# A change to a kernel

A Trainium2 kernel in raw Bass. Each change is traced through the code before it is run; then its result is given, and at the end why.

## The inputs

From the reference program:

~~~python
D_MODEL = 1024
BATCH = 1
SEQ = 1024
DEPTH = 2
N_MEM = 256
D_MAIN = D_MODEL
N_POOL_GROUPS = 4
POOL_WINDOWS = (2, 4, 8, 16)
POOL_GROUP = D_MAIN // N_POOL_GROUPS
FOX_HEADS = 16
FOX_HEAD_DIM = D_MAIN // FOX_HEADS
MEM_HEADS = 4
MEM_HEAD_DIM = 128
D_MEM = MEM_HEADS * MEM_HEAD_DIM
D_MIX = D_MAIN + D_MEM
D_IN = 2 * D_MIX
N_A = DEPTH // 2
N_B = DEPTH - N_A
Q_BLOCK = 128
ALPHA = (2 * DEPTH) ** 0.25
BETA = (8 * DEPTH) ** -0.25
LN_EPS = 1e-5
DEPTH_2 = 1
MIX_WIDTH = D_MODEL
GMLP_WIDTH = MIX_WIDTH // 2
RWKV_WIDTH = MIX_WIDTH - GMLP_WIDTH
HEAD_DIM = 64
GMLP_HEADS = GMLP_WIDTH // HEAD_DIM
RWKV_HEADS = RWKV_WIDTH // HEAD_DIM
CHUNK = 128
DECAY_LORA = 32
ICLR_LORA = 32
GATE_LORA = 96
RWKV_PROJ = 3 * RWKV_WIDTH + DECAY_LORA + ICLR_LORA + GATE_LORA
IN_WIDTH = 2 * GMLP_WIDTH + RWKV_PROJ
N_GROUPS = 4
EXPERTS_PER_GROUP = 8
N_EXPERTS = N_GROUPS * EXPERTS_PER_GROUP
TOP_K = 2
EXPERT_HIDDEN = 512
MOE_BLOCK = 128
RMS_EPS = 1e-6
GN_EPS = 64e-5
def setup_inputs(seed=0):
    out = dict(first_inputs(seed))
    for name, value in second_inputs(seed + 1).items():
        if name != "x":
            out[name + "_2"] = value
    return out
def setup_inputs(seed=0):
    import zlib
    import numpy as np
    out = dict(_drawn_inputs(seed))
    spreads = {}
    factors = {'mem': 2.888,
     'w_mem_kv': 2.747,
     'pool_scale': 3.359,
     'ada_b_2': 4.137,
     'norm1_g_2': 3.245,
     'gmlp_ln_w_2': 8.0,
     'gmlp_ln_b_2': 8.0,
     'gmlp_bs_2': 3.234,
     'rwkv_w2_2': 8.0,
     'rwkv_k_k_2': 21.809,
     'rwkv_k_a_2': 4.827,
     'rwkv_gn_w_2': 8.0,
     'rwkv_gn_b_2': 39.903,
     'norm2_g_2': 3.248,
     'router_group_b_2': 8.0,
     'router_expert_b_2': 25.15}
    for name, (base, spread) in spreads.items():
        noise = np.random.default_rng([zlib.crc32(name.encode()), seed]).standard_normal(out[name].shape)
        drawn = base * np.exp(spread * noise) if base else spread * noise
        out[name] = __import__('jax').numpy.asarray(drawn.astype(out[name].dtype))
    for name, factor in factors.items():
        out[name] = (out[name] * factor).astype(out[name].dtype)
    return out
~~~

## The kernel

This version passes the check below. Parts that the changes do not touch are left out, as marked.

~~~python
import math
from contextlib import ExitStack
import concourse.bass as bass
from concourse import mybir
F32 = mybir.dt.float32
F32R = mybir.dt.float32r
BF16 = mybir.dt.bfloat16
I32 = mybir.dt.int32
U32 = mybir.dt.uint32
ALU = mybir.AluOpType
ACT = mybir.ActivationFunctionType
X = mybir.AxisListType.X
P = 128
D = 1024
S = 1024
NT = S // P
ND = D // P
HALF = 512
NH = S // HALF
# ... lines 20 to 26 left out
MEM_HEADS = 4
MEM_SCALE = 128.0 ** -0.5
NY = ND + MEM_HEADS
GATE0 = NY
POOL_WINDOWS = (2, 4, 8, 16)
# ... lines 32 to 37 left out
        self.banks, self.full, self.free = banks, full, free
# ... lines 39 to 42 left out
        before = self.n - len(self.banks)
        return self.banks[self.at[key] % len(self.banks)], (before if before > 0 else None)
    def next(self):
        before = self.n + 1 - len(self.banks)
        return self.banks[self.n % len(self.banks)], (before if before > 0 else None)
    def nth(self, key):
        return self.at[key] + 1
# ... lines 50 to 53 left out
        self.sem, self.n = sem, 0
# ... lines 55 to 60 left out
        self.nc, self.ctx = nc, ctx
        self.of_stage = None
    def sem(self, name):
        if self.of_stage is None:
            return self.ctx.enter_context(self.nc.semaphore(name))
        self.of_stage.append(self.nc.alloc_semaphore(name=name))
        return self.of_stage[-1]
# ... lines 68 to 73 left out
    def sb(self, name, shape, dt=F32, ctx=None, **options):
        return (ctx or self.ctx).enter_context(self.nc.sbuf_tensor(name, shape, dt, **options))
# ... lines 76 to 78 left out
def keep_warm(nc, E, pe, ring, n):
    bank, free = ring.next()
    wait(pe, ring.free, free)
    for _ in range(n):
        nc.tensor.matmul(bank[:, 0:P], E.ident[:], E.ident[:], start=True, stop=True)
class SplitX:
    def __init__(self, nc, E, name):
        self.nc, self.E = nc, E
        self.hi_set = E.sem(name + "_x_hi_set")
    def round(self, act):
        for d in range(ND):
            self.nc.scalar.copy(self.E.x_hi[:, d, :], self.E.xT[:, d, :]).then_inc(self.hi_set, 1)
    def rest(self, dve):
        E = self.E
        for d in range(ND):
            dve.wait_ge(self.hi_set, d + 1)
            self.nc.vector.tensor_tensor(E.x_lo[:, d, :], E.xT[:, d, :], E.x_hi[:, d, :].bitcast(F32), ALU.subtract)
class SplitProducts:
    def __init__(self, nc, E, name, st, used):
        self.nc, self.E, self.used = nc, E, used
        self.slots = [E.sb(f"{name}_{i}", [P, ND, P], ctx=st) for i in range(2)]
# ... lines 100 to 122 stand in the diff
            last = self.nc.tensor.matmul(bank[:], lo[:, d, :], E.x_hi[:, d, cols], start=False, stop=(d == ND - 1))
        return last
def stage_constants(nc, E, A):
    with ExitStack() as st:
# ... lines 127 to 132 left out
        turned = Ring(E.banks[0:4], E.sem("turn_full"), E.sem("turn_free"))
        turned2 = Ring(E.banks[4:8], E.sem("turn2_full"), E.sem("turn2_free"))
# ... lines 135 to 138 left out
        with nc.Block() as block:
            @block.sync
            def _(sp):
                sp.dma_start(mem_rows[:], A["mem"].rearrange("o (m p) d -> p (o m) d", p=P)).then_inc(mem_landed, 16)
                xv = A["x"].rearrange("o (t p) d -> p (o t) d", p=P)
                sp.dma_start(x_rows[:, 0:4, :], xv[:, 0:4, :]).then_inc(x_landed, 16)
                sp.dma_start(x_rows[:, 4:8, :], xv[:, 4:8, :]).then_inc(x_landed2, 16)
                sp.dma_start(E.pool_scale[:], A["pool_scale_cols"]).then_inc(small_landed, 16)
                sp.dma_start(E.b_forget[:], A["b_forget"].rearrange("(h o) -> h o", o=1)).then_inc(small_landed, 16)
# ... lines 148 to 153 stand in the diff
                nc.gpsimd.memset(E.ident[:], 0.0).then_inc(id_set, 1)
                nc.gpsimd.memset(E.causal[:], 0.0).then_inc(id_set, 1)
                pool.wait_ge(id_set, 2)
                nc.gpsimd.affine_select(out=E.ident[:], in_=E.ident[:], compare_op=ALU.not_equal, fill=1.0, base=0,
                                        pattern=[[-1, P]], channel_multiplier=1).then_inc(id_set, 1)
                nc.gpsimd.affine_select(out=E.causal[:], in_=E.causal[:], compare_op=ALU.is_ge, fill=MASKED, base=0,
                                        pattern=[[-1, P]], channel_multiplier=1).then_inc(id_set, 1)
                for g, w in enumerate(POOL_WINDOWS):
                    nc.gpsimd.iota(E.icount[:, g, :], pattern=[[1, PAD]], base=1, channel_multiplier=0,
                                   allow_small_or_imprecise_dtypes=True).then_inc(const_set, 1)
# ... lines 164 to 189 left out
            def _(act):
                evacuate(act, nc.scalar.copy, turned, 0)
            @block.vector
            def _(dve):
                link = Chain(E.dve_chain)
                link.n = E.chain_n
                dve.wait_ge(const_set, len(POOL_WINDOWS))
                for g, w in enumerate(POOL_WINDOWS):
                    link(dve, nc.vector.tensor_scalar(E.icount[:, g, :], E.icount[:, g, :], float(w), None, ALU.min))
                link(dve, nc.vector.reciprocal(E.icount[:], E.icount[:]))
                link(dve, nc.vector.memset(E.ones[:], 1.0))
                link(dve, nc.vector.memset(E.eps_ln[:], LN_EPS))
                link(dve, nc.vector.memset(E.eps_rms[:], RMS_EPS))
                link(dve, nc.vector.memset(E.eps_gn[:], GN_EPS))
                evacuate(dve, nc.vector.tensor_copy, turned2, 1)
                E.chain_n = link.n
def stage_memory_kv(nc, E, A):
    with ExitStack() as st:
        halves, landed = E.kv_w, E.kv_landed
        ring = Ring(E.banks, E.sem("mkv_full"), E.sem("mkv_free"))
        split = SplitX(nc, E, "kv")
        with nc.Block() as block:
            @block.tensor
            def _(pe):
                pe.wait_ge(landed[0], 16)
# ... lines 215 to 220 left out
                pe.wait_ge(landed[1], 16)
# ... lines 222 to 228 left out
            def _(act):
                split.round(act)
                for h in range(MEM_HEADS):
                    act.wait_ge(ring.full, ring.nth(("k", h)))
                    nc.scalar.copy(E.mkT[:, h, :], ring.bank(("k", h))[:, 0:N_MEM])
# ... lines 234 to 239 stand in the diff
class MemoryAttention:
    def __init__(self, nc, E, layer, ringA, ringD, st):
        self.nc, self.E, self.ringA, self.ringD = nc, E, ringA, ringD
# ... lines 243 to 275 left out
        for hf in range(NH):
# ... lines 277 to 302 left out
        for hf in range(NH):
# ... lines 304 to 325 left out
def stage_layer0(nc, E, A):
    with ExitStack() as st:
# ... lines 328 to 334 left out
        ringA = Ring(E.banks[0:4], E.sem("l0A_full"), E.sem("l0A_free"))
        ringD = Ring(E.banks[4:8], E.sem("l0D_full"), E.sem("l0D_free"))
        pm_set = E.sem("pm_set")
        attn = MemoryAttention(nc, E, 0, ringA, ringD, st)
        win = A["w_in"][0].rearrange("(c p) n -> p c n", p=P)
        G = len(POOL_WINDOWS)
# ... lines 341 to 346 left out
        def used(eng, n):
            kind, c, _ = order[n]
            ring = ringD if kind in "uq" else ringA
            eng.wait_ge(ring.full, ring.nth((kind, n // 6, c, NH - 1)))
        split = SplitProducts(nc, E, "w0", st, used)
# ... lines 352 to 363 left out
        with nc.Block() as block:
            @block.tensor
            def _(pe):
                def project(g):
                    for kind, c, col in order[6 * g:6 * g + 6]:
                        n = 6 * g + (("u", "u", "g", "g", "q", "m").index(kind) + (c if kind in "ug" else 0))
                        ring = ringD if kind in "uq" else ringA
                        for hf in range(NH):
                            bank, free = ring.take((kind, g, c, hf))
                            wait(pe, ring.free, free)
                            split.project(pe, bank, n, hf).then_inc(ring.full, 1)
                keep_warm(nc, E, pe, ringD, 28)
                project(0)
                for g in range(G):
                    pe.wait_ge(ringD.free, ringD.nth(("q", g, 0, 1)))
                    attn.scores(pe, g, qT)
                    if g + 1 < G:
# ... lines 381 to 393 left out
# ... lines 394 to 405 stand in the diff
            @block.scalar
            def _(act):
                def gates(g):
                    for kind, c in (("g", 0), ("g", 1), ("m", 0)):
                        for hf in range(NH):
                            key = (kind, g, c, hf)
                            act.wait_ge(ringA.full, ringA.nth(key))
                            to = E.yT[:, 2 * pool_of[g] + c if kind == "g" else ND + g, :]
                            nc.scalar.activation(to[:, hf * HALF:(hf + 1) * HALF], ringA.bank(key)[:], ACT.Silu).then_inc(ringA.free, 1)
                gates(0)
                for g in range(G):
                    attn.exps(act, g)
                    if g + 1 < G:
                        gates(g + 1)
                    attn.evacuate(act, g)
            @block.vector
            def _(dve):
# ... lines 423 to 427 left out
                def pool_mean(g, c):
# ... lines 429 to 435 left out
                    if g > 0 and c == 0:
                        dve.wait_ge(ringD.full, ringD.nth(("mix", g - 1, 1, NH - 1)))
# ... lines 438 to 465 left out
        self.nc, self.E, self.ring, self.rows_set, self.to, self.scale, self.shift = nc, E, ring, rows_set, to, scale, shift
        self.rows = [E.sb(f"{name}_rows{i}", [P, D], ctx=st) for i in range(2)]
# ... lines 468 to 503 left out
def stage_out(nc, E, A, layer, rows_in, rows_out, modulate=False, whole=NY):
# ... lines 505 to 513 stand in the diff
        wo_hi_set, wo_split, y_hi_set, y_split = (E.sem(x + n) for x in ("wo_hi_set", "wo_split", "y_hi_set", "y_split"))
# ... lines 515 to 517 left out
        mv = E.sb("ln_mv" + n, [P, 2], ctx=st)
        dev = E.sb("ln_dev" + n, [P, 1], ctx=st)
        rstd = E.sb("ln_rstd" + n, [P, 1], ctx=st)
        NX = 2 if SPLIT else 3
# ... lines 522 to 529 stand in the diff
        norm = NormTurn(nc, E, "n1", ringA, st, rows_set, E.xT, E.mod[:, ND:2 * ND], E.mod[:, 0:ND]) if modulate else None
        with nc.Block() as block:
            @block.tensor
            def _(pe):
                def turn(t):
# ... lines 535 to 538 left out
                    for h in range(2):
                        bank, free = ringA.take(("t", t, h))
                        wait(pe, ringA.free, free)
                        for c in range(4):
                            last = nc.tensor.transpose(bank[:, c * P:(c + 1) * P], xs[t % NX][:, (4 * h + c) * P:(4 * h + c + 1) * P], E.ident[:])
                        last.then_inc(ringA.full, 1)
                keep_warm(nc, E, pe, ringD, 17)
                for t in range(NT):
                    banks = []
                    for hf in range(2):
                        bank, free = ringD.take(("y", t, hf))
                        wait(pe, ringD.free, free)
# ... lines 551 to 557 stand in the diff
                        if c == whole:
                            pe.wait_ge(y_split, t + 1)
# ... lines 560 to 566 stand in the diff
                                nc.tensor.matmul(banks[hf][:], hi, wo_lo[:, c, cols], start=False, stop=False)
# ... lines 568 to 573 stand in the diff
                turn(NT - 1)
                keep_warm(nc, E, pe, ringD, 10)
            @block.sync
            def _(sp):
                def load_x(t):
                    if t >= NX:
                        sp.wait_ge(stored[t % NX], 16 * (t // NX))
# ... lines 581 to 587 stand in the diff
                for t in range(NX):
# ... lines 589 to 594 left out
                if layer == 0:
# ... lines 596 to 601 stand in the diff
            def _(pool):
                for t in range(NT if SPLIT else 0):
                    cols = slice(t * P, (t + 1) * P)
                    if t >= 2:
                        pool.wait_ge(ringD.full, ringD.nth(("y", t - 2, 1)))
                    nc.gpsimd.tensor_copy(y_hi[t % 2][:], E.yT[:, whole:NY, cols]).then_inc(y_hi_set, 1)
                    pool.wait_ge(y_hi_set, t + 1)
                    nc.gpsimd.tensor_tensor(E.y_lo[:, whole:NY, cols], E.yT[:, whole:NY, cols], y_hi[t % 2][:].bitcast(F32),
                                            ALU.subtract).then_inc(y_split, 1)
            @block.scalar
            def _(act):
                for c in range(whole, NY):
                    if c % 2 == 0 or c == whole:
                        act.wait_ge(wo_landed[c // 2], 16)
                    nc.scalar.copy(wo_hi[:, c - whole, :], wo[:, c, :]).then_inc(wo_hi_set, 1)
                def evacuate(t):
# ... lines 618 to 620 left out
                    for h in range(2):
                        act.wait_ge(ringA.full, ringA.nth(("t", t, h)))
                        nc.scalar.copy(E.x_hi[:, 4 * h:4 * h + 4, t * P:(t + 1) * P],
                                       ringA.bank(("t", t, h)).rearrange("p (c n) -> p c n", c=4)).then_inc(x_hi_set, 1)
                for t in range(NT):
                    act.wait_ge(var_set, t + 1)
                    nc.scalar.activation(dev[:], mv[:, 1:2], ACT.Sqrt, bias=E.eps_ln[:]).then_inc(dev_set, 1)
# ... lines 628 to 633 left out
            def _(dve):
                link = Chain(E.dve_chain)
                link.n = E.chain_n
                def rest(t):
                    for h in range(2):
                        to = (slice(0, P), slice(4 * h, 4 * h + 4), slice(t * P, (t + 1) * P))
                        dve.wait_ge(x_hi_set, 2 * t + h + 1)
# ... lines 641 to 668 left out
class Forget:
    def __init__(self, nc, E, A, ring, room, st):
        self.nc, self.E, self.A, self.ring = nc, E, A, ring
# ... lines 672 to 675 left out
        self.landed, self.stored = E.sem("wf_landed"), E.sem("cum_stored")
        self.set = {x: E.sem(f"f_{x}_set") for x in ("hi", "split", "logit", "abs", "exp", "log", "ncum")}
    def load(self, sp):
        wf = self.A["w_kv_shared"].rearrange("(c p) n -> p c n", p=P)[:, :, 2 * D:2 * D + FOX_HEADS]
        sp.dma_start(self.wf[:], wf).then_inc(self.landed, 16)
# ... lines 681 to 683 left out
    def split(self, pool):
        nc = self.nc
        pool.wait_ge(self.landed, 16)
        nc.gpsimd.tensor_copy(self.wf_hi[:], self.wf[:]).then_inc(self.set["hi"], 1)
        pool.wait_ge(self.set["hi"], 1)
        nc.gpsimd.tensor_tensor(self.wf_lo[:], self.wf[:], self.wf_hi[:].bitcast(F32), ALU.subtract).then_inc(self.set["split"], 1)
    def logits(self, pe):
        nc, E = self.nc, self.E
        pe.wait_ge(self.set["split"], 1)
        for hf in range(NH):
# ... lines 694 to 711 left out
        for hf in range(NH):
# ... lines 713 to 723 left out
def stage_fox(nc, E, A):
    NP = FOX_HEADS // 2
    STEPS = NP * NT
    HQ = 2 * P
    with ExitStack() as st:
# ... lines 729 to 738 left out
        pT_hi, pT_lo = ([E.sb(f"fox_pT_{x}{j}", [P, NT, HQ], F32R, ctx=st) for j in range(2)] for x in ("hi", "lo"))
        y_lo = E.sb("fox_y_lo", [P, HQ], ctx=st)
# ... lines 741 to 746 left out
        ringP = Ring(E.banks[6:7], E.sem("foxP_full"), E.sem("foxP_free"))
# ... lines 748 to 750 left out
        win = A["w_in"][1].rearrange("(c p) n -> p c n", p=P)
        wkv = A["w_kv_shared"].rearrange("(c p) n -> p c n", p=P)
        pieces, loads = [], []
# ... lines 754 to 788 left out
        with nc.Block() as block:
            @block.tensor
            def _(pe):
                def project(k, d0, d1):
# ... lines 793 to 799 left out
                    hi, lo = w_hi[m % 2], w_lo[m % 2]
# ... lines 801 to 868 left out
            def _(sp):
# ... lines 870 to 878 left out
                for m in range(FIRST, len(loads)):
                    load_w(m)
# ... lines 881 to 886 stand in the diff
                nc.gpsimd.tensor_copy(causal[:], E.causal[:]).then_inc(mask_set, 1)
                for m in range(FIRST, len(loads)):
                    b = m % 2
                    pool.wait_ge(w_landed, 16 * (m - FIRST + 1))
                    pool.wait_ge(ringP.full, ringP.nth(last_of_load[m - 2]))
                    nc.gpsimd.tensor_copy(w_hi[b][:], land[:]).then_inc(w_hi_set, 1)
                    pool.wait_ge(w_hi_set, m - FIRST + 1)
                    nc.gpsimd.tensor_tensor(w_lo[b][:], land[:], w_hi[b][:].bitcast(F32), ALU.subtract).then_inc(w_split, 1)
            @block.scalar
            def _(act):
                def evacuate_piece(k):
                    kind, c, hf, _ = pieces[k]
                    act.wait_ge(ringP.full, ringP.nth((kind, c, hf)))
# ... lines 900 to 910 left out
                    ins.then_inc(ringP.free, 1)
# ... lines 912 to 1009 left out
def stage_memory_and_gates(nc, E, A, layer):
    n = f"{layer}"
    with ExitStack() as st:
        NW = 4
# ... lines 1014 to 1017 left out
        landed = E.w1_landed + [E.sem(f"wm_landed{i}") for i in range(2, NW)]
        w_hi_set, w_split = E.sem("wm_hi_set"), E.sem("wm_split")
        qT = [E.sb(f"mem_qT{i}", [P, S], ctx=st) for i in range(2)]
        ringA = Ring(E.banks[0:4], E.sem("mA_full"), E.sem("mA_free"))
        ringD = Ring(E.banks[4:8], E.sem("mD_full"), E.sem("mD_free"))
# ... lines 1023 to 1031 left out
        ahead = [("fox_q", 0), ("fox_k", 0)]
        wkv = A["w_mem_kv"][layer].rearrange("(c p) n -> p c n", p=P)
        win = A["w_in"][layer].rearrange("(c p) n -> p c n", p=P)
# ... lines 1035 to 1038 left out
        with nc.Block() as block:
            @block.tensor
            def _(pe):
# ... lines 1042 to 1054 left out
                def project(h):
                    for k, kind in enumerate("qm"):
                        m = KV + 2 * h + k
                        pe.wait_ge(w_split, m - KV + 1)
                        hi, lo = w_hi[m % 2], w_lo[m % NW]
# ... lines 1060 to 1091 left out
            def _(sp):
                def load(m):
                    kind, h = (order + ahead)[m]
                    if m >= NW:
                        used(sp, m - NW)
                    if kind == "fox_q":
                        src = win[:, :, 0:P]
                    elif kind == "fox_k":
                        src = A["w_kv_shared"].rearrange("(c p) n -> p c n", p=P)[:, :, 0:P]
                    elif kind in "kv":
                        src = wkv[:, :, (h + (MEM_HEADS if kind == "v" else 0)) * P:(h + 1 + (MEM_HEADS if kind == "v" else 0)) * P]
                    else:
                        col = (ND if kind == "q" else GATE0 + ND) + h
                        src = win[:, :, col * P:(col + 1) * P]
                    sp.dma_start(w[m % NW][:], src).then_inc(landed[m % NW], 16)
# ... lines 1107 to 1131 left out
            def _(pool):
                forget.split(pool)
                for m in range(KV, len(order + ahead)):
                    k = m - KV
                    pool.wait_ge(landed[m % NW], 16 * (m // NW + 1))
                    if k >= 2:
                        used(pool, m - 2)
                    nc.gpsimd.tensor_copy(w_hi[m % 2][:], w[m % NW][:]).then_inc(w_hi_set, 1)
                    pool.wait_ge(w_hi_set, k + 1)
                    nc.gpsimd.tensor_tensor(w_lo[m % NW][:], w[m % NW][:], w_hi[m % 2][:].bitcast(F32), ALU.subtract).then_inc(w_split, 1)
# ... lines 1142 to 1200 left out
GW = 512
RW = 512
# ... lines 1203 to 1206 left out
LORA, GATE_LORA = 32, 96
# ... lines 1208 to 1211 left out
class Modulation:
# ... lines 1213 to 1218 left out
        self.nc, self.E, self.A, self.ring = nc, E, A, ring
        self.w = [E.sb(f"ada_{i}", [P, self.HD_, HALF], ctx=st) for i in range(2)]
        self.landed = [E.sem(f"ada_landed{i}") for i in range(2)]
# ... lines 1222 to 1225 left out
        self.rows = [E.sb(f"gate_rows{i}", [P, HALF], ctx=st) for i in range(2)]
        self.small, self.stored = E.sem("ada_small"), E.sem("gates_stored")
# ... lines 1228 to 1230 left out
        A, gain = self.A, self.gain
        for to, src in ((self.c_cols[:], A["c_2_cols"]), (self.b[:], A["ada_b_2_cols"]),
                        (gain[:, 0:ND], A["norm1_g_2_cols"]), (gain[:, ND:2 * ND], A["norm2_g_2_cols"])):
# ... lines 1234 to 1236 left out
        for hf in range(2):
            g0 = self.GATES[2 * i + hf] * HALF
            sp.dma_start(self.rows[hf][:], self.A["ada_b_2"][0:1, g0:g0 + HALF].broadcast_to([P, HALF])).then_inc(self.b_landed[hf], 16)
    def load(self, sp, m):
        g, half = m // 2, m % 2
        if m >= 2:
            sp.wait_ge(self.summed, m - 1)
        wv = self.A["ada_w_2"][0].rearrange("(c p) n -> p c n", p=P)
        sp.dma_start(self.w[half][:], wv[:, half * self.HD_:(half + 1) * self.HD_, g * HALF:(g + 1) * HALF]).then_inc(self.landed[half], 16)
    def store(self, sp, i):
        for hf in range(2):
# ... lines 1248 to 1254 left out
        V, to = self.nc.vector, self.sum[g % self.SUMS][:]
# ... lines 1256 to 1273 left out
        nc, E, part = self.nc, self.E, self.sum[g % self.SUMS]
# ... lines 1275 to 1284 left out
        V, E, ring = self.nc.vector, self.E, self.ring
# ... lines 1286 to 1295 left out
    def gains(self, dve, link):
        V, E, ring = self.nc.vector, self.E, self.ring
        dve.wait_ge(ring.free, ring.nth(("ada", self.NG - 1)))
        for i in range(2):
# ... lines 1300 to 1313 stand in the diff
        LORAS = ((0, 2 * LORA), (2 * LORA, GATE_LORA))
        mu_x = [E.sb(f"mu_x{i}", [n, 1], ctx=st) for i, (_, n) in enumerate(LORAS)]
        xwa = E.sb("xwa", [2 * LORA, S], ctx=st)
# ... lines 1317 to 1324 left out
        full = E.sb("m_full", [P, P], ctx=st)
# ... lines 1326 to 1343 left out
        ringA = Ring(E.banks[0:4], E.sem("rwA_full"), E.sem("rwA_free"))
        ringD = Ring(E.banks[4:8], E.sem("rwD_full"), E.sem("rwD_free"))
# ... lines 1346 to 1350 left out
        w_in = A["w_in_2"][0].rearrange("(c p) n -> p c n", p=P)
        win = w_in[:, :, 2 * GW:]
# ... lines 1353 to 1382 left out
        with nc.Block() as block:
            @block.tensor
            def _(pe):
                def take(ring, key):
                    bank, free = ring.take(key)
                    wait(pe, ring.free, free)
# ... lines 1389 to 1395 stand in the diff
                            for d in range(ND):
                                last = nc.tensor.matmul(bank[0:n, :], wl[:, d, lo:lo + n], E.hT[:, d, hf * HALF:(hf + 1) * HALF],
# ... lines 1398 to 1408 left out
                def small_(c):
                    pe.wait_ge(S_["lora"], 1)
                    pe.wait_ge(S_["tanh"], 1)
                    pe.wait_ge(small, 16 * E.n_small)
# ... lines 1413 to 1451 left out
                def a_part(c):
                    aT, bT, kT, rT = at, bt, k, r[c % 2]
                    for name, left, right in (("ab", bT, aT), ("X", aT, bT), ("ak", kT, aT), ("rb", bT, rT), ("rk", kT, rT)):
                        banks = [take(ringD, (name, c, j)) for j in range(2)]
# ... lines 1456 to 1543 left out
                keep_warm(nc, E, pe, ringA, 10)
# ... lines 1545 to 1551 stand in the diff
                                (kac, A["rwkv_k_a_2_cols"]), (rkc, A["rwkv_r_k_2_cols"])):
                    sp.dma_start(to, src).then_inc(small, 16)
                    n += 1
                assert n == E.n_small
                def load(m):
                    if m >= NW:
                        sp.wait_ge(ringA.full, ringA.nth((KIND[(m - NW) % 3], (m - NW) // 3, 1)))
                    col = (m % 3) * RW + (m // 3) * P
                    sp.dma_start(w[m % NW][:], win[:, :, col:col + P]).then_inc(w_landed[m % NW], 16)
                turns = iter(units)
                def load_uv(q):
                    if q > 0:
                        sp.wait_ge(ringA.full, ringA.nth(("uv", q - 1, NT - 1)))
                    sp.dma_start(w_uv[:], w_in[:, :, q * UVW:(q + 1) * UVW]).then_inc(uv_landed, 16)
# ... lines 1566 to 1880 left out
N_GROUPS, PER_GROUP = 4, 8
EXPERTS = N_GROUPS * PER_GROUP
# ... lines 1883 to 1889 left out
def stage_mix(nc, E, A, rows_in, rows_out, normed_out, y_slots):
# ... lines 1891 to 1893 left out
    with ExitStack() as st:
        sb = lambda name, shape, dt=F32: E.sb(name, shape, dt, ctx=st)
# ... lines 1896 to 1904 left out
        STREAMS = ("n", "mt", "uv", "qt", "yi", "v")
        stream = {x: [sb(f"s_{x}{i}", [P, 2 * GW if x == "uv" else 512]) for i in range(2)] for x in STREAMS}
        landed = {x: [E.sem(f"s_{x}_landed{i}") for i in range(2)] for x in STREAMS}
# ... lines 1908 to 1913 left out
        yT_hi, yT_lo = ([sb(f"y2T_{x}{i}", [P, ND, P], F32R) for i in range(2)] for x in ("hi", "lo"))
# ... lines 1915 to 1920 left out
        small = E.sem("mix_small")
# ... lines 1922 to 1929 left out
        ringA = Ring(E.banks[0:4], E.sem("mixA_full"), E.sem("mixA_free"))
        ringD = Ring(E.banks[4:8], E.sem("mixD_full"), E.sem("mixD_free"))
# ... lines 1932 to 2067 left out
                    sp.wait_ge(sems["rows"], t + 1)
# ... lines 2069 to 2115 left out
            def _(pool):
                nc.gpsimd.memset(zeros[:], 0.0).then_inc(zeros_set, 1)
                pool.wait_ge(w_landed["ws"], 16)
                nc.gpsimd.affine_select(out=ws[:], in_=ws[:], compare_op=ALU.is_ge, fill=0.0, base=0,
                                        pattern=[[0, H], [-1, P]], channel_multiplier=1).then_inc(sems["tril"], 1)
# ... lines 2121 to 2239 left out
                        V.tensor_tensor(yT_lo[t % 2][:, c4, :], ringA.bank(("yT", t, h)).rearrange("p (c n) -> p c n", c=4),
                                        yT_hi[t % 2][:, c4, :].bitcast(F32), ALU.subtract).then_inc(ringA.free, 1)
# ... lines 2242 to 2254 left out
                    ins.then_inc(sems["rows"], 1)
# ... lines 2256 to 2282 left out
SPLIT_PIECES = ("g0", "g1", "u0", "d0", "d1")
def stage_experts(nc, E, A, normed, y_slots):
    NR = N_GROUPS + EXPERTS
    with ExitStack() as st:
        sb = lambda name, shape, dt=F32: E.sb(name, shape, dt, ctx=st)
# ... lines 2288 to 2290 left out
        best, gprob, first, top0, top1, top2, over, at, den = (sb(x, [P, NT]) for x in ("best", "gprob", "first", "top0", "top1", "top2", "over", "at_", "den"))
# ... lines 2292 to 2296 left out
        before = sb("before", [P, P])
# ... lines 2298 to 2302 left out
        PIECE = ND * EH // 2
        land = {x: sb("land_" + x, [P, PIECE]) for x in SPLIT_PIECES}
        whole = [sb(f"land_u1_{i}", [P, PIECE]) for i in range(2)]
        w_hi, w_lo = ({x: sb(f"{h}_{x}", [P, PIECE], F32R) for x in SPLIT_PIECES} for h in ("hi", "lo"))
# ... lines 2307 to 2316 left out
        landed, hi_set, lo_set = ({x: E.sem(f"{n}_{x}") for x in SPLIT_PIECES} for n in ("landed", "hi_set", "lo_set"))
# ... lines 2318 to 2320 left out
        O = {x: E.sem("over_" + x) for x in steps + ("hi_set", "lo_set", "xg_landed", "y_stored", "through")}
# ... lines 2322 to 2354 left out
        with nc.Block() as block:
# ... lines 2356 to 2365 left out
                def load(x, b):
                    need(sp, lo_set[x], b)
                    sp.dma_start(chunks(land[x][:], x), piece_of(x, expert(b))).then_inc(landed[x], 16)
# ... lines 2369 to 2420 left out
            def _(pe):
# ... lines 2422 to 2499 left out
                def further(j):
                    split = lambda x: pe.wait_ge(O["lo_set"], j * len(SPLIT_PIECES) + SPLIT_PIECES.index(x) + 1)
# ... lines 2502 to 2545 left out
            def _(act):
# ... lines 2547 to 2551 left out
                def hi(x, b):
# ... lines 2553 to 2592 left out
            def _(dve):
# ... lines 2594 to 2601 left out
                def lo(x, b):
# ... lines 2603 to 2738 left out
        sb = lambda name, shape, dt=F32: E.sb(name, shape, dt, ctx=st)
# ... lines 2740 to 2749 left out
            def _(sp):
                sp.dma_start(gain[:], A["final_norm_g_2"].rearrange("(o d) -> o d", o=1).broadcast_to([P, D])).then_inc(rows_landed, 16)
                for t in range(NT):
                    sp.dma_start(x[t][:], rows_in[t * P:(t + 1) * P, :]).then_inc(x_in[t], 16)
                for t in range(NT):
                    sp.wait_ge(ready, t + 1)
                    sp.dma_start(A["out"][0, t * P:(t + 1) * P, :], x[t][:]).then_inc(E.out_stored, 16)
                sp.wait_ge(E.out_stored, 16 * NT)
            @block.gpsimd
            def _(pool):
                for t in range(NT):
                    for k in range(TOP_K):
                        nc.gpsimd.indirect_dma_start(y[k][t][:], None, y_slots[:, :],
                                                     bass.IndirectOffsetOnAxis(ap=E.slot[k][:, t:t + 1], axis=0)).then_inc(y_in[t], 16)
            @block.scalar
            def _(act):
                for t in range(NT + 1):
                    if t < NT:
                        act.wait_ge(y_in[t], 32)
                        nc.scalar.activation(y[0][t][:], y[0][t][:], ACT.Copy, scale=E.weight[0][:, t:t + 1]).then_inc(weighted, 1)
                    if t >= 1:
                        act.wait_ge(scaled, t)
                        nc.scalar.activation(sq[:], x[t - 1][:], ACT.Square, accum_out=ss[:, t - 1:t]).then_inc(sq_set, 1)
                        act.wait_ge(sq_set, t)
                        nc.scalar.activation(dev[:, t - 1:t], ss[:, t - 1:t], ACT.Sqrt, bias=E.eps_rms[:], scale=1.0 / D).then_inc(dev_set, 1)
# ... lines 2775 to 2794 left out
def build_program(nc, A):
    with ExitStack() as ctx:
        E = Env(nc, ctx)
        E.psum = ctx.enter_context(nc.psum_tensor("psum", [P, 8 * HALF], F32))
        E.banks = [E.psum[:, i * HALF:(i + 1) * HALF] for i in range(8)]
        E.dve_chain = E.sem("dve_chain")
# ... lines 2801 to 2806 stand in the diff
        x2_rows = nc.dram_tensor("x2_rows", (S, D), F32, kind="Internal").ap()
# ... lines 2808 to 2811 left out
        E.ident = E.sb("ident", [P, P])
        E.ones = E.sb("ones", [P, P])
        E.eps_ln = E.sb("eps_ln", [P, 1])
        E.eps_rms = E.sb("eps_rms", [P, 1])
        E.eps_gn = E.sb("eps_gn", [P, 1])
        E.mod = E.sb("mod", [P, 6 * ND])
        E.causal = E.sb("causal", [P, P])
        E.icount = E.sb("icount", [P, len(POOL_WINDOWS), PAD])
        E.pool_scale = E.sb("pool_scale", [P, ND])
        E.b_forget = E.sb("b_forget_col", [FOX_HEADS, 1])
        E.gates = nc.dram_tensor("gate_rows_dram", (P, 2 * D), F32, kind="Internal").ap()
        E.v_dram, E.yi_dram = (nc.dram_tensor(x, (P, NT, RW), F32, kind="Internal").ap() for x in ("v_rows", "yi_rows"))
        E.uv_dram = nc.dram_tensor("uv_rows_dram", (P, NT, 2 * GW), F32, kind="Internal").ap()
        E.mt_dram, E.n_dram, E.qt_dram = (nc.dram_tensor(x, (P, NPAIR * S), F32, kind="Internal").ap() for x in ("mt", "n", "qt"))
# ... lines 2826 to 2839 stand in the diff
                    E.kv_w = [E.sb(f"mkv_w{i}", [P, ND, HALF], ctx=kv, side="right") for i in range(2)]
                    E.run(stage_constants, A)
                    split = ExitStack()
                    E.x_hi, E.x_lo = halves("x0", split)
                    E.run(stage_memory_kv, A)
# ... lines 2845 to 2850 stand in the diff
                    E.w1 = [E.sb(f"w1_{i}", [P, ND, P], ctx=raw, side="right") for i in range(2)]
                E.w1_lo = [E.sb(f"w1_lo{i}", [P, ND, P], F32R, ctx=split, side="right") for i in range(2)]
                E.run(stage_out, A, 0, x0_rows, x1_rows)
                E.w1_hi = [E.sb(f"w1_hi{i}", [P, ND, P], F32R, ctx=split, side="right") for i in range(2)]
# ... lines 2855 to 2857 left out
            modulated = ExitStack()
            E.xT = far("hT", modulated)
# ... lines 2860 to 2865 stand in the diff
            E.xg = E.sb("xg", [GATE_LORA, S], ctx=second)
            E.rw = E.sb("rw", [P, ND, N_GROUPS + EXPERTS], ctx=second)
            E.rb = E.sb("rb", [P, N_GROUPS + EXPERTS], ctx=second)
# ... lines 2869 to 2884 left out
    arrays, A = {}, {}
# ... lines 2886 to 2896 left out
        A[name] = nc.dram_tensor(f"in_{name}", a.shape, _mybir.dt.from_np(a.dtype), kind="ExternalInput").ap()
# ... lines 2898 to 2901 left out
~~~

## The check

Each version is built for the chip and then run in the instruction-level simulator with its race detector on. The run must end, and the outputs must be finite and agree with the reference within bounds. A version can fail by a data race, a semaphore race, a deadlock, NaN or inf, wrong values, a read of memory that it has not written, or a refusal by the build. The simulator fills memory that was never written with NaN and refuses most reads of bytes that still belong to an earlier tile.

## Change 1, to the kernel above

~~~diff
--- before.py
+++ after.py
@@ -100,23 +100,27 @@
         self.landed = [E.sem(f"{name}_landed{i}") for i in range(2)]
         self.hi, self.lo = ([E.sb(f"{name}_{x}{i}", [P, ND, P], F32R, ctx=st) for i in range(2)] for x in ("hi", "lo"))
         self.hi_set, self.split = E.sem(name + "_hi_set"), E.sem(name + "_split")
+        self.ahead = len(E.w0_hi)
     def load(self, sp, n, src):
-        if n >= 2:
-            sp.wait_ge(self.split, n - 1)
+        if n >= self.ahead + 2:
+            sp.wait_ge(self.split, n - self.ahead - 1)
         sp.dma_start(self.slots[n % 2][:], src).then_inc(self.landed[n % 2], 16)
-    def split_weights(self, pool, end, start=0):
-        for n in range(start, end):
+    def split_weights(self, pool, end):
+        for n in range(self.ahead, end):
             b = n % 2
-            if n >= 2:
+            if n >= self.ahead + 2:
                 self.used(pool, n - 2)
-            pool.wait_ge(self.landed[b], 16 * (n // 2 + 1))
+            pool.wait_ge(self.landed[b], 16 * ((n - self.ahead) // 2 + 1))
             self.nc.gpsimd.tensor_copy(self.hi[b][:], self.slots[b][:]).then_inc(self.hi_set, 1)
-            pool.wait_ge(self.hi_set, n + 1)
+            pool.wait_ge(self.hi_set, n - self.ahead + 1)
             self.nc.gpsimd.tensor_tensor(self.lo[b][:], self.slots[b][:], self.hi[b][:].bitcast(F32), ALU.subtract).then_inc(self.split, 1)
     def project(self, pe, bank, n, hf):
         E, cols = self.E, slice(hf * HALF, (hf + 1) * HALF)
-        pe.wait_ge(self.split, n + 1)
-        hi, lo = self.hi[n % 2], self.lo[n % 2]
+        if n < self.ahead:
+            hi, lo = E.w0_hi[n], E.w0_lo[n]
+        else:
+            pe.wait_ge(self.split, n - self.ahead + 1)
+            hi, lo = self.hi[n % 2], self.lo[n % 2]
         for d in range(ND):
             self.nc.tensor.matmul(bank[:], hi[:, d, :], E.x_hi[:, d, cols], start=(d == 0), stop=False)
             self.nc.tensor.matmul(bank[:], hi[:, d, :], E.x_lo[:, d, cols], start=False, stop=False)
@@ -148,6 +152,10 @@
                 wv = A["w_mem_kv"][0].rearrange("(c p) n -> p c n", p=P)
                 for i in range(2):
                     sp.dma_start(E.kv_w[i][:], wv[:, :, i * HALF:(i + 1) * HALF]).then_inc(E.kv_landed[i], 16)
+                win = A["w_in"][0].rearrange("(c p) n -> p c n", p=P)
+                for i in range(2):
+                    col = (2 * (len(POOL_WINDOWS) - 1) + i) * P
+                    sp.dma_start(E.w0[i], win[:, :, col:col + P]).then_inc(E.w0_landed[i], 16)
                 sp.wait_ge(small_landed, 32)
             @block.gpsimd
             def _(pool):
@@ -234,6 +242,14 @@
                 for m in range(NM):
                     act.wait_ge(ring.full, ring.nth(("v", m)))
                     nc.scalar.copy(E.mv[:, m, :], ring.bank(("v", m))[:])
+            @block.gpsimd
+            def _(pool):
+                hi_set = E.sem("w0_first_hi_set")
+                for i in range(2):
+                    pool.wait_ge(E.w0_landed[i], 16)
+                    nc.gpsimd.tensor_copy(E.w0_hi[i], E.w0[i]).then_inc(hi_set, 1)
+                    pool.wait_ge(hi_set, i + 1)
+                    nc.gpsimd.tensor_tensor(E.w0_lo[i], E.w0[i], E.w0_hi[i].bitcast(F32), ALU.subtract)
             @block.vector
             def _(dve):
                 split.rest(dve)
@@ -394,12 +410,18 @@
             @block.sync
             def _(sp):
                 for n, (kind, c, col) in enumerate(order):
-                    split.load(sp, n, win[:, :, col * P:(col + 1) * P])
+                    if n >= split.ahead:
+                        split.load(sp, n, win[:, :, col * P:(col + 1) * P])
                     if n % 6 == 1:
                         g = n // 6
                         if g > 1:
                             sp.wait_ge(ringD.full, ringD.nth(("mix", g - 2, 1, NH - 1)))
                         sp.dma_start(pool_w[g % 2][:], A["pool_w"][0, pool_of[g]].rearrange("(k p) d -> p k d", p=P)).then_inc(pool_w_landed[g % 2], 16)
+                wo_rows = A["w_out"][0].rearrange("(c p) n -> p c n", p=P)
+                sp.wait_ge(ringA.full, ringA.nth(("s", G - 1, NT // 2 - 1)))
+                sp.dma_start(E.wo_first[0], wo_rows[:, 0, :]).then_inc(E.wo_first_landed[0], 16)
+                sp.wait_ge(ringD.full, ringD.nth(("o", G - 1, NH - 1)))
+                sp.dma_start(E.wo_first[1], wo_rows[:, 1, :]).then_inc(E.wo_first_landed[1], 16)
             @block.gpsimd
             def _(pool):
                 split.split_weights(pool, len(order))
@@ -505,9 +527,12 @@
     n = f"{layer}"
     with ExitStack() as st:
         SPLIT = NY - whole
-        with ExitStack() as raw:
-            wo = E.sb("wo" + n, [P, NY, D], ctx=raw)
-        wo_lo = E.sb("wo_lo" + n, [P, NY, D], F32R, ctx=st)
+        if layer == 0:
+            wo = E.sb("wo0", [P, NY, D], ctx=st)
+            wo_landed = [None] + [E.sem(f"wo_landed{n}_{i}") for i in range(1, 6)]
+        else:
+            wo, wo_landed = E.wo1, E.wo1_landed
+            wo_lo = E.sb("wo_lo1", [P, NY, D], F32R, ctx=st, side="right")
         if SPLIT:
             wo_hi = E.sb("wo_hi" + n, [P, SPLIT, D], F32R, ctx=st)
             y_hi = [E.sb(f"y_hi{n}_{i}", [P, SPLIT, P], F32R, ctx=st) for i in range(2)]
@@ -522,8 +547,7 @@
         xs = [E.sb(f"x_tile{n}_{i}", [P, D], ctx=st) for i in range(NX)]
         x_landed = [E.sem(f"x_tile_landed{n}_{i}") for i in range(NX)]
         stored = [E.sem(f"x_stored{n}_{i}") for i in range(NX)]
-        wo_landed = [E.sem(f"wo_landed{n}_{i}") for i in range(6)]
-        ln_landed, x_hi_set = E.sem("ln_landed" + n), E.sem("out_x_hi_set" + n)
+        ln_landed, x_hi_set, whole_used = E.sem("ln_landed" + n), E.sem("out_x_hi_set" + n), E.sem("whole_used" + n)
         var_set, dev_set, rows_set = E.sem("var_set" + n), E.sem("dev_set" + n), E.sem("rows_set" + n)
         ringD = Ring(E.banks[0:4], E.sem("outD_full" + n), E.sem("outD_free" + n))
         ringA = Ring(E.banks[4:8], E.sem("outA_full" + n), E.sem("outA_free" + n))
@@ -551,7 +575,9 @@
                         banks.append(bank)
                     for c in range(NY):
                         first, final = c == 0, c == NY - 1
-                        if t == 0 and c < whole and c % 2 == 0:
+                        if t == 0 and layer == 0 and c < 2:
+                            pe.wait_ge(E.wo_first_landed[c], 16)
+                        elif t == 0 and c < whole and c % 2 == 0:
                             pe.wait_ge(wo_landed[c // 2], 16)
                         if t == 0 and c >= whole:
                             pe.wait_ge(wo_split, c - whole + 1)
@@ -560,7 +586,8 @@
                         for hf in range(2):
                             cols = slice(hf * HALF, (hf + 1) * HALF)
                             if c < whole:
-                                last = nc.tensor.matmul(banks[hf][:], E.yT[:, c, t * P:(t + 1) * P], wo[:, c, cols], start=first, stop=final)
+                                rows = E.wo_first[c][:, cols] if layer == 0 and c < 2 else wo[:, c, cols]
+                                last = nc.tensor.matmul(banks[hf][:], E.yT[:, c, t * P:(t + 1) * P], rows, start=first, stop=final)
                             else:
                                 hi, w_hi = y_hi[t % 2][:, c - whole, :], wo_hi[:, c - whole, cols]
                                 nc.tensor.matmul(banks[hf][:], hi, w_hi, start=first, stop=False)
@@ -568,6 +595,8 @@
                                 last = nc.tensor.matmul(banks[hf][:], E.y_lo[:, c, t * P:(t + 1) * P], w_hi, start=False, stop=final)
                             if final:
                                 last.then_inc(ringD.full, 1)
+                        if layer == 1 and t == NT - 1 and c == whole - 1:
+                            last.then_inc(whole_used, 1)
                     if t > 0:
                         turn(t - 1)
                 keep_warm(nc, E, pe, ringD, 30 if modulate else 14)
@@ -581,7 +610,7 @@
                         sp.wait_ge(ringA.full, ringA.nth(("t", t - NX, 1)))
                     sp.dma_start(xs[t % NX][:], rows_in[t * P:(t + 1) * P, :]).then_inc(x_landed[t % NX], 16)
                 wv = A["w_out"][layer].rearrange("(c p) n -> p c n", p=P)
-                for i in range(6):
+                for i in range(1, 6 if layer == 0 else 0):
                     sp.dma_start(wo[:, 2 * i:2 * i + 2, :], wv[:, 2 * i:2 * i + 2, :]).then_inc(wo_landed[i], 16)
                 sp.dma_start(gain[:], A["ln_g"][layer:layer + 1, :].broadcast_to([P, D])).then_inc(ln_landed, 16)
                 sp.dma_start(shift[:], A["ln_b"][layer:layer + 1, :].broadcast_to([P, D])).then_inc(ln_landed, 16)
@@ -596,6 +625,10 @@
                     wkv = A["w_mem_kv"][1].rearrange("(c p) n -> p c n", p=P)
                     for i in range(2):
                         sp.dma_start(E.w1[i][:], wkv[:, :, i * P:(i + 1) * P]).then_inc(E.w1_landed[i], 16)
+                else:
+                    win = A["w_in_2"][0].rearrange("(c p) n -> p c n", p=P)
+                    sp.wait_ge(whole_used, 1)
+                    sp.dma_start(E.w_lora[:], win[:, :, 3 * RW:3 * RW + 2 * LORA + GATE_LORA]).then_inc(E.w_lora_landed, 16)
                 for i in range(NX):
                     sp.wait_ge(stored[i], 16 * ((NT - 1 - i) // NX + 1))
             @block.gpsimd
@@ -881,6 +914,10 @@
                     if loads[m] == ("v", loads[m][1]) and loads[m][1] > 0:
                         for j in range(2):
                             load_ncum(2 * loads[m][1] + j)
+                wo_rows = A["w_out"][1].rearrange("(c p) n -> p c n", p=P)
+                sp.wait_ge(ringP.full, ringP.nth(tuple(pieces[-1][:3])))
+                for i in range(6):
+                    sp.dma_start(E.wo1[:, 2 * i:2 * i + 2, :], wo_rows[:, 2 * i:2 * i + 2, :]).then_inc(E.wo1_landed[i], 16)
             @block.gpsimd
             def _(pool):
                 nc.gpsimd.tensor_copy(ident[:], E.ident[:]).then_inc(mask_set, 1)
@@ -1300,14 +1337,13 @@
             m = E.mod[:, (1 + 3 * i) * ND:(2 + 3 * i) * ND]
             link(dve, V.scalar_tensor_tensor(m, m, 1.0, self.gain[:, i * ND:(i + 1) * ND], ALU.add, ALU.mult))
 def stage_rwkv_pairs(nc, E, A):
-    n0 = 3 * RW
     with ExitStack() as st:
         NW = 3
         w = [E.sb(f"wr_{i}", [P, ND, P], ctx=st) for i in range(NW)]
         w_landed = [E.sem(f"wr_landed{i}") for i in range(NW)]
-        wl = E.sb("w_lora", [P, ND, 2 * LORA + GATE_LORA], ctx=st)
+        wl = E.w_lora
         wa2 = E.sb("wa2", [2 * LORA, RW], ctx=st)
-        small, wl_landed = E.sem("rwkv_small"), E.sem("w_lora_landed")
+        small = E.sem("rwkv_small")
         cols = E.sb("rwkv_cols", [P, 12 + 4 * 6], ctx=st)
         mu, w0c, a0c, kkc, kac, rkc = (cols[:, 0:12], *(cols[:, 12 + 4 * i:16 + 4 * i] for i in range(5)))
         ka1 = cols[:, 32:36]
@@ -1389,7 +1425,7 @@
                     return bank
                 def lora():
                     keep_warm(nc, E, pe, ringA, 20)
-                    pe.wait_ge(wl_landed, 16)
+                    pe.wait_ge(E.w_lora_landed, 16)
                     for i, (lo, n) in enumerate(LORAS):
                         for hf in range(NH):
                             bank = take(ringA, ("lora", i, hf))
@@ -1545,7 +1581,6 @@
             @block.sync
             def _(sp):
                 n = 0
-                sp.dma_start(wl[:], win[:, :, n0:n0 + 2 * LORA + GATE_LORA]).then_inc(wl_landed, 16)
                 for to, src in ((wa2[of_w, :], A["rwkv_w2_2"][0]), (wa2[of_a, :], A["rwkv_a2_2"][0]),
                                 (mu, A["mu_main_cols"]), (mu_x[0][of_w, :], A["mu_w_col"]), (mu_x[0][of_a, :], A["mu_a_col"]), (mu_x[1][:], A["mu_g_col"]),
                                 (w0c, A["rwkv_w0_2_cols"]), (a0c, A["rwkv_a0_2_cols"]), (kkc, A["rwkv_k_k_2_cols"]),
@@ -2801,6 +2836,10 @@
         E.chain_n = 0
         E.kv_landed = [E.sem(f"mkv_landed{i}") for i in range(2)]
         E.out_stored = E.sem("out_stored")
+        E.w0_landed = [E.sem(f"w0_first_landed{i}") for i in range(2)]
+        E.wo_first_landed = [E.sem(f"wo_first_landed{i}") for i in range(2)]
+        E.wo1_landed = [E.sem(f"wo1_ahead_landed{i}") for i in range(6)]
+        E.w_lora_landed = E.sem("w_lora_ahead_landed")
         E.w1_landed = [E.sem(f"w1_landed{i}") for i in range(2)]
         E.ncum_rows = nc.dram_tensor("ncum_rows", (FOX_HEADS, S), F32, kind="Internal").ap()
         x1_rows = nc.dram_tensor("x1_rows", (S, D), F32, kind="Internal").ap()
@@ -2826,14 +2865,21 @@
         E.n_small, E.n_masks = 11, 1
         far = lambda name, st: E.sb(name, [P, ND, S], ctx=st, side="right")
         halves = lambda name, st: [E.sb(name + n, [P, ND, S], F32R, ctx=st) for n in ("_hi", "_lo")]
+        with ExitStack() as later:
+            E.sb("logits_place", [P, NT, N_GROUPS + EXPERTS], ctx=later)
+            E.w_lora = E.sb("w_lora", [P, ND, 2 * LORA + GATE_LORA], ctx=later)
         with ExitStack() as first:
             with ExitStack() as whole:
                 E.yT = E.sb("yT", [P, NY, S], ctx=whole)
             E.y_lo = E.sb("yT_lo", [P, NY, S], F32R, ctx=first)
+            block_of = lambda tile, c: tile[:, c, :].rearrange("p (d n) -> p d n", d=ND)
+            E.w0, E.w0_lo = ([block_of(tile, i) for i in range(2)] for tile in (E.yT, E.y_lo))
+            E.w0_hi = [block_of(E.y_lo, 2 + i) for i in range(2)]
             with ExitStack() as memory:
                 E.memT = E.sb("memT", [P, ND, N_MEM], ctx=memory)
                 E.mkT = E.sb("mkT", [P, MEM_HEADS, N_MEM], ctx=memory)
                 E.mv = E.sb("mv", [P, NM, HALF], ctx=memory)
+                E.wo_first = [tile[:].rearrange("p a n -> p (a n)") for tile in (E.mkT, E.mv)]
                 with ExitStack() as whole:
                     E.xT = far("x0T", whole)
                     kv = ExitStack()
@@ -2845,6 +2891,9 @@
                     kv.close()
                 with split:
                     E.run(stage_layer0, A)
+                with ExitStack() as raw:
+                    far("hT_place", raw)
+                    E.wo1 = E.sb("wo1", [P, NY, D], ctx=raw, side="right")
                 split = ExitStack()
                 E.x_hi, E.x_lo = (E.sb("x1" + n, [P, ND, S], F32R, ctx=split, side="right") for n in ("_hi", "_lo"))
                 with ExitStack() as raw:
@@ -2860,6 +2909,7 @@
             E.run(stage_out, A, 1, x1_rows, x2_rows, modulate=True, whole=2)
         E.logits = E.sb("logits", [P, NT, N_GROUPS + EXPERTS])
         with ExitStack() as second:
+            E.w_lora = E.sb("w_lora_kept", [P, ND, 2 * LORA + GATE_LORA], ctx=second)
             E.bonus = E.sb("bonus", [P, NT, 2 * NPAIR], ctx=second)
             E.carry = E.sb("carry", [P, NPAIR, NC], ctx=second)
             E.ident2 = E.sb("ident2", [P, HD], ctx=second)
~~~

### Trace

1. Hunks in order.
   - SplitProducts: `ahead` = 2. Load, split and project counts shift by `ahead`; n = 0, 1 come from `E.w0_hi`, `E.w0_lo`.
   - stage_constants: two DMAs into `E.w0[i]`, semaphores `E.w0_landed`.
   - stage_memory_kv: a gpsimd block splits these.
   - stage_layer0: sync skips n < 2; two DMAs go into `E.wo_first` (bytes of `mkT`, `mv`).
   - stage_out: layer 0 keeps `wo0`; layer 1 takes `E.wo1`, with `wo_lo1` on the right. `whole_used` is new, and a DMA into `E.w_lora` is added.
   - stage_fox: six DMAs into `E.wo1`.
   - stage_rwkv_pairs: `wl = E.w_lora`; its own DMA and semaphore go away.
   - build_program: semaphores and placeholder allocations.

2. SplitProducts counts. For n = 2, 3 the load has no wait (`n >= 4` is false). n = 4 waits split >= 1, the split of n = 2, which frees slot 0. `landed[b]`: n = 2 and n = 3 wait 16, n = 4 waits 32; each is the first or second load of its slot. `hi_set` waits 1 for n = 2. Project n = 2 waits split >= 1 and n = 23 waits 22, and 22 splits are made. Pool at n = 4 waits for use of n = 2. All agree.

3. Are `w0`, `w0_hi` and `w0_lo` laid out safely? `E.yT` is allocated in a `whole` stack that closes, then `E.y_lo` takes the same left place, so `w0[i]` and `w0_lo[i]` are the same block i and `w0_hi[i]` is block 2 + i. Each block is 1024 floats, which is ND * P. The pool waits landed 16, copies, waits `hi_set` i + 1, then subtracts in place. The subtract carries no increment, and its readers are in the next stage's Block. The stage end must order that; the code of `E.run` is left out. The DVE's `x_lo` writes in the same Block also carry no increment and are read by the next stage's matmuls, so the Block boundary already has to order such writes.

4. Can layer 0 overwrite those blocks too early? `gates(g)` writes block `2 * pool_of[g] + c` after `ringA.full` for that group. The new column is 2 * 3 + i, which fits a `pool_of[0]` of 3 (its line is left out); then group 0 writes blocks 6 and 7. Blocks 0 to 3 would be written by later groups, whose matmuls follow project(0) on the PE. The Trainium skill's TensorE page says matmuls complete in program order, so the full count covers the earlier reads.

5. `wo_first`. `mkT` is [P, 4, 256] and `mv` is [P, 2, 512]: 1024 floats each, the width of one `w_out` row block. The first DMA waits for the last score product, the second for the last output product. The keys `("s", G - 1, 3)` and `("o", G - 1, 1)` come from left-out lines. Both tiles belong to `memory`, which by indentation is still open around `E.run(stage_out, A, 0, ...)`. The PE waits `E.wo_first_landed[c]` at t = 0, c = 0 and 1. At c = 2 it waits `wo_landed[1]`, so the `None` at index 0 is never used. Layer 0 has SPLIT = 0, so the missing `wo_lo` is not reached in the printed PE lines.

6. `wo1` bytes. On the right side, `hT_place` takes 32 KiB and `wo1` the next 48 KiB, 32 to 80. During fox the right side holds `x1_hi` 0 to 32, `x1_lo` 32 to 64, `w1_lo` 64 to 72 and `w1_hi` 72 to 80. Does the DMA in fox hit live bytes? It waits `ringP.full` for `pieces[-1]`, the last projection, after which those operands have no printed reader. In stage_out 1, `hT` again takes 0 to 32 and `wo_lo1` 32 to 80, the same bytes as `wo1`, so the in-place split keeps its meaning. `wo1_landed` is waited on both by ACT (c from 2) and by PE (c = 0).

7. `w_lora` bytes. `logits_place` is 8 * 36 * 4 = 1152 B and `w_lora` is 8 * 160 * 4 = 5120 B, so `w_lora` spans 1152 to 6272 of the area where `yT` begins: blocks 0 and 1 (0 to 8192). Their last readers are the matmuls at t = 7, c = 0 and 1. `last.then_inc(whole_used, 1)` sits at c = whole - 1 = 1 of t = 7, and sync waits for it. Pool touches only `whole:NY`, blocks 2 and up. After `first` closes, `E.logits` and `w_lora_kept` take the same offsets. The PE waits `E.w_lora_landed` 16. Ordering and address hold.

8. Does the moved DMA fetch the same columns? The removed line read `win[:, :, n0:n0 + 2 * LORA + GATE_LORA]` with `n0 = 3 * RW`, where stage_rwkv_pairs has `win = w_in[:, :, 2 * GW:]`. The start was thus 1024 + 1536 = 2560, the end 2720, which equals IN_WIDTH = 2 * 512 + 1536 + 160.

   The new line in stage_out has `win = A["w_in_2"][0].rearrange("(c p) n -> p c n", p=P)`, with no `2 * GW` slice, then `win[:, :, 3 * RW:3 * RW + 2 * LORA + GATE_LORA]`: columns 1536 to 1696. Is `A["w_in_2"]` perhaps already cut? No: `w_in[:, :, q * UVW:(q + 1) * UVW]` loads the u/v part from the same full rearrangement, and `win` is cut from it by `2 * GW`. Columns 1536 to 2048 are the second RWKV projection (1024 + RW onwards), so the tile holds 160 columns of that weight instead of the decay, iclr and gate LoRA input weights.

9. Consequence. `lora()` multiplies `wl[:, d, lo:lo + n]` with `E.hT` for both LORAS, so decay, iclr and gate inputs are all computed from the wrong weights. Shape, bounds and dtype are legal: 1696 is below 2720, and the data are finite inputs. Nothing later reloads `E.w_lora`. The `n == E.n_small` assertion is unaffected, since the removed DMA did not advance `n`.

10. Are the wrong numbers likely to become inf? The inputs are ordinary weights of the same matrix, and a "tanh" semaphore sits on this path; the remaining lines are left out. Finite wrong output is the likelier result. The gate scales the whole RWKV half of the mix, so the error should be far outside a rounding bound, and expert routing may also change.

11. Weighing. The counts, the aliases at `yT`, `mkT`/`mv`, the right side and `w_lora` close on printed lines apart from a few left-out keys. The column offset short by `2 * GW` = 1024 is certain on every schedule and raises no build or race complaint. The forecast is that the version runs to the end with finite but wrong outputs.

Verdict before the run: it gives wrong values (chance of passing: 3 in 100).

### Result

The version read memory that it had not written, or went out of bounds.

~~~text
RuntimeError: Attempt to read data for sbuf tensor w_lora_kept (id: 139) accessed memory that's potentially conflicting with
  - w_lora (line 75, 
~~~

## Trying a fix

The message, cut after `line 75, `, refuses a read through `w_lora_kept` (id 139) of bytes that belong to `w_lora`; line 75 is the allocation in `sb`. Stage_out 1 fills those bytes by `sp.dma_start(E.w_lora[:], ...)`. Afterwards the added `E.w_lora = E.sb("w_lora_kept", ...)` rebinds the name to a tile nothing writes, and `wl = E.w_lora` reads it in `lora()`. Equal addresses, as in step 7, do not make it the written tile. A repair has to read through the written handle while `w_lora_kept` only reserves the space, as `hT_place` does; a copy would add needless work. A second slip, found in step 8, sits behind it: the load starts at 1536, whereas 2 * 512 + 3 * 512 = 2560 is needed.

~~~diff
--- before.py
+++ after.py
@@ -629,5 +629,6 @@
                     win = A["w_in_2"][0].rearrange("(c p) n -> p c n", p=P)
                     sp.wait_ge(whole_used, 1)
-                    sp.dma_start(E.w_lora[:], win[:, :, 3 * RW:3 * RW + 2 * LORA + GATE_LORA]).then_inc(E.w_lora_landed, 16)
+                    n0 = 2 * GW + 3 * RW
+                    sp.dma_start(E.w_lora[:], win[:, :, n0:n0 + 2 * LORA + GATE_LORA]).then_inc(E.w_lora_landed, 16)
                 for i in range(NX):
                     sp.wait_ge(stored[i], 16 * ((NT - 1 - i) // NX + 1))
@@ -2910,5 +2911,5 @@
         E.logits = E.sb("logits", [P, NT, N_GROUPS + EXPERTS])
         with ExitStack() as second:
-            E.w_lora = E.sb("w_lora_kept", [P, ND, 2 * LORA + GATE_LORA], ctx=second)
+            E.sb("w_lora_kept", [P, ND, 2 * LORA + GATE_LORA], ctx=second)
             E.bonus = E.sb("bonus", [P, NT, 2 * NPAIR], ctx=second)
             E.carry = E.sb("carry", [P, NPAIR, NC], ctx=second)
~~~

Writer and reader of the LoRA weights now share the handle `w_lora`, and `w_lora_kept` still keeps later tiles off its 5120 bytes. The load covers columns 2560 to 2720, exactly the removed range. No count, wait or space total changes. The remaining risk is that the early stop hid another fault in the later stages, or that a left-out line uses these bytes. A pass is much likelier than not. Chance of passing: 88 in 100.

The patched version passed the check.

The run confirms the two hunks together, in the simulator and not on a chip; neither was tested alone. The column hunk cures wrong data. The handle hunk leaves address, order and bytes as they were and satisfies the ownership check. Nothing of the change is given up: the LoRA load stays in `stage_out`. The try's "a tile nothing writes" holds for the printed lines; parts of `stage_rwkv_pairs` are left out.

## Why change 1 failed

The check states the rule that decides the case: most reads of bytes that still belong to an earlier tile are refused. Before the change, `stage_rwkv_pairs` allocated, loaded and read `wl` under one handle in one stage, so the loaded weights had no second name.

On the layout worked out here a chip would read the landed data under either name, since it addresses bytes and the semaphore orders the read. That objection is the checker's only (not run on a chip).

The second fault would harm a chip. A slice of the full `w_in_2` has to carry the `2 * GW` that the old slice got from `win = w_in[:, :, 2 * GW:]`.

The trace in hindsight. Step 7 says: "`E.logits` and `w_lora_kept` take the same offsets ... Ordering and address hold." That is true of address and order, but the step stopped there and never asked which handle wrote the bytes. The assignment to `E.w_lora` placed after `E.run(stage_out, A, 1, ...)`, together with the check's sentence on bytes that belong to an earlier tile, shows the refusal. `E.wo1`, beside it, is read through the handle that its DMA wrote.

Step 8's wrong columns are a real second fault, and the patched version mends it. It would be met only in the output comparison, which the failing run did not reach, and no run shown isolates it. Step 11 therefore ranked a later fault first and was wrong to count `w_lora` among the places that close. Its forecast that the version runs to the end is false too. Step 9 rests on the same omission: it takes `wl` for the loaded tile, which is right for the bytes but not for the handle, so in this run `lora()` could not reach the product it describes. Step 10 carries this on.

To carry over. When a change prefetches into a placeholder and later allocates a second tensor over the same bytes, check that the reader uses the handle the DMA wrote; this simulator refuses most reads of those bytes through the new name even where address and ordering agree.
